# A change to a kernel

A Trainium2 kernel in Tile for eight cores. Each change is traced through the code before it is run; then its result is given, and at the end why.

## The inputs

From the reference program:

~~~python
D_MODEL = 1024
BATCH = 1
SEQ = 256
DEPTH = 2
N_MIXERS = 2
N_HEADS = 8
HEAD_DIM = D_MODEL // N_HEADS
ATTN_WIDTH = N_HEADS * HEAD_DIM
BLOCK = 256
TOPK_BLOCKS = 3
QUERY_CHUNK = 32
CONV_WIDTH = 3
D_FF = int(math.ceil((8 * D_MODEL / 3) / 256) * 256)
N_ATTN_LAYERS = (DEPTH + 1) // 2
N_CONV_LAYERS = DEPTH // 2
EPS = 1e-6
kernel_name = "hybrid_moba_shortconv_adaln"
_drawn_inputs = setup_float32
def setup_float32(seed: int = 0) -> dict:
    key = jax.random.key(0)
    ks = jax.random.split(key, 16)
    f32 = jnp.float32
    nrm = lambda k, shape, s: (jax.random.normal(k, shape, f32) * s)
    return {
        "x": nrm(ks[0], (BATCH, SEQ, D_MODEL), 1.0),
        "c": nrm(ks[1], (BATCH, D_MODEL), 1.0),
        "w_ada": nrm(ks[2], (DEPTH, D_MODEL, 6 * D_MODEL), 0.5 * D_MODEL ** -0.5),
        "b_ada": nrm(ks[3], (DEPTH, 6 * D_MODEL), 0.02),
        "norm_mix": 1.0 + nrm(ks[4], (DEPTH, D_MODEL), 0.02),
        "norm_ffn": 1.0 + nrm(ks[5], (DEPTH, D_MODEL), 0.02),
        "w_qkv": nrm(ks[6], (N_ATTN_LAYERS, D_MODEL, 3 * ATTN_WIDTH), D_MODEL ** -0.5),
        "w_o": nrm(ks[7], (N_ATTN_LAYERS, ATTN_WIDTH, D_MODEL), ATTN_WIDTH ** -0.5),
        "q_gain": 1.0 + nrm(ks[8], (N_ATTN_LAYERS, HEAD_DIM), 0.02),
        "k_gain": 1.0 + nrm(ks[9], (N_ATTN_LAYERS, HEAD_DIM), 0.02),
        "w_in": nrm(ks[10], (N_CONV_LAYERS, D_MODEL, 3 * D_MODEL), D_MODEL ** -0.5),
        "conv_w": nrm(ks[11], (N_CONV_LAYERS, CONV_WIDTH, D_MODEL), CONV_WIDTH ** -0.5),
        "w_out": nrm(ks[12], (N_CONV_LAYERS, D_MODEL, D_MODEL), D_MODEL ** -0.5),
        "w_gate_up": nrm(ks[13], (DEPTH, D_MODEL, 2 * D_FF), D_MODEL ** -0.5),
        "w_down": nrm(ks[14], (DEPTH, D_FF, D_MODEL), D_FF ** -0.5),
    }
def setup_float32(seed=0):
    import zlib
    import numpy as np
    out = dict(_drawn_inputs(seed))
    spreads = {}
    factors = {'norm_mix': 4.619, 'norm_ffn': 6.491, 'q_gain': 8.0, 'k_gain': 8.0}
    for name, (base, spread) in spreads.items():
        noise = np.random.default_rng([zlib.crc32(name.encode()), seed]).standard_normal(out[name].shape)
        drawn = base * np.exp(spread * noise) if base else spread * noise
        out[name] = __import__('jax').numpy.asarray(drawn.astype(out[name].dtype))
    for name, factor in factors.items():
        out[name] = (out[name] * factor).astype(out[name].dtype)
    return out
def setup_inputs():
    return {k: jnp.asarray(v).astype(jnp.bfloat16) for k, v in setup_float32(0).items()}
~~~

## The kernel

This version passes the check below.

~~~python
from concourse import bass, mybir
ALL = ("core_a", "core_b", "hbm")
BF = mybir.dt.bfloat16
F32 = mybir.dt.float32
AF = mybir.ActivationFunctionType
OP = mybir.AluOpType
AX = mybir.AxisListType
EPS = 1e-6
FT = (128, 128, 96)
LNEXP = "natural_log_exp_and_others"
SILU = "silu_and_others"
H = range(2)
def input_shard_spec():
    return {
        "c": (None, ALL),
        "w_ada": (None, ALL, None),
        "w_o": (None, None, ALL),
        "w_out": (None, None, ALL),
        "w_down": (None, ALL, None),
        "conv_w": (None, None, ALL),
    }
def kernel(tc, ins, outs):
    nc = tc.nc
    out = outs[0]
    with (
        tc.sbuf_pool(name="w", bufs=1) as wp,
        tc.sbuf_pool(name="a", bufs=1) as ap,
        tc.sbuf_pool(name="t", bufs=3) as tp,
        tc.sbuf_pool(name="g", bufs=6) as gp,
        tc.psum_pool(name="psA", bufs=4) as psA,
        tc.psum_pool(name="psS", bufs=2) as psS,
        tc.psum_pool(name="psT", bufs=1) as psT,
        tc.psum_pool(name="psW", bufs=1) as psW,
        tc.manual_schedule(),
    ):
        V, S, T, G, Y = nc.vector, nc.scalar, nc.tensor, nc.gpsimd, nc.sync
        def bank():
            return psA.tile([128, 512], F32, name="mm")
        def small():
            return psS.tile([128, 512], F32, name="sm")
        cT = ap.tile([128, 1], BF, name="cT")
        wada = [wp.tile([128, 2048], BF, name=f"wada{i}") for i in range(6)]
        xt = [ap.tile([128, 1024], BF, name=f"xt{h}") for h in H]
        Y.dma_start(out=cT[:], in_=ins["c"].rearrange("o p -> p o"))
        S.dma_start(out=wada[0][:], in_=ins["w_ada"][0, :, 0:2048])
        for h in H:
            Y.dma_start(out=xt[h][:], in_=ins["x"][0, h * 128 : (h + 1) * 128, :])
        epst = ap.tile([128, 1], F32, name="epst")
        V.memset(epst[:], EPS)
        onb = ap.tile([128, 512], BF, name="onb")
        V.memset(onb[:], 1.0)
        onf = ap.tile([128, 128], F32, name="onf")
        V.memset(onf[:], 1.0)
        idf = ap.tile([128, 128], F32, name="idf")
        G.memset(idf[:], 0.0)
        G.affine_select(out=idf[:], in_=idf[:], compare_op=OP.not_equal, fill=1.0, base=0,
                        pattern=[[-1, 128]], channel_multiplier=1)
        negm = ap.tile([128, 128], BF, name="negm")
        G.memset(negm[:], 0.0)
        G.affine_select(out=negm[:], in_=negm[:], compare_op=OP.is_ge, fill=-1e30, base=0,
                        pattern=[[-1, 128]], channel_multiplier=1)
        idb = ap.tile([128, 128], BF, name="idb")
        V.tensor_copy(idb[:], idf[:])
        cu = ap.tile([128, 258], BF, name="cu")
        V.memset(cu[:, 0:2], 0.0)
        vpid = V.partition_id()
        pw = psW.tile([128, 512], F32, name="warm")
        def warm(n):
            for _ in range(n):
                T.matmul(pw[:], lhsT=onb[:, 0:128], rhs=onb[:], start=True, stop=True)
        S.preload_act_table_set(LNEXP)
        prm = ap.tile([128, 128], BF, name="prm")
        prm2 = ap.tile([2, 128], BF, name="prm2")
        prm3 = ap.tile([3, 128], BF, name="prm3")
        Y.dma_start(out=prm[0:96, :], in_=ins["b_ada"].rearrange("l (m f) -> (l m) f", f=128))
        Y.dma_start(out=prm[96:112, :], in_=ins["norm_mix"].rearrange("l (m f) -> (l m) f", f=128))
        Y.dma_start(out=prm[112:128, :], in_=ins["norm_ffn"].rearrange("l (m f) -> (l m) f", f=128))
        e = ap.tile([128, 1], F32, name="e")
        S.activation(e[:], cT[:], AF.Exp, scale=-1.0)
        pid = Y.partition_id()
        wq = [wp.tile([128, 8, 128], BF, name=f"wq{c}") for c in range(3)]
        wo = wp.tile([128, 8, 128], BF, name="wo")
        gu = [[wp.tile([128, 4, 352], BF, name=f"gu{l}_{i}") for i in range(4)] for l in range(2)]
        wd = [[wp.tile([FT[j], 1024], BF, name=f"wd{l}_{j}") for j in range(3)] for l in range(2)]
        win = [wp.tile([128, 8, 128], BF, name=f"win{c}") for c in range(3)]
        wou = wp.tile([128, 8, 128], BF, name="wou")
        flow = []
        def load(dst, src, depth=5, gate=None):
            d = Y.dma_start(out=dst, in_=src)
            sync = mybir.DependencyInfo(mybir.DependencyClass.Sync, mybir.DependencyReason.DATA)
            if len(flow) >= depth:
                tc.add_manual_dep(d.ins, flow[-depth].ins.name, sync, reason="paced load")
            if gate is not None:
                tc.add_manual_dep(d.ins, gate.ins.name, sync, reason="load behind an exchange")
            flow.append(d)
        def load_gu(l, kh, **kw):
            guv = ins["w_gate_up"][l].rearrange("(k p) (c f) -> p k c f", p=128, c=2)
            for c in range(2):
                load(gu[l][c * 2 + kh][:], guv[:, kh * 4 : kh * 4 + 4, c, bass.ds(pid * 352, 352)], **kw)
        def load_wd(l, **kw):
            for j in range(3):
                load(wd[l][j][:], ins["w_down"][l, j * 128 : j * 128 + FT[j], :], **kw)
        def load_cols(dst, src, halves=(0, 1), **kw):
            for kh in halves:
                load(dst[:, kh * 4 : kh * 4 + 4, :], src[:, kh * 4 : kh * 4 + 4, :], **kw)
        def load_ada(i, **kw):
            l, q = divmod(i, 3)
            for p in range(2):
                load(wada[i][:, p * 1024 : p * 1024 + 1024],
                     ins["w_ada"][l, :, q * 2048 + p * 1024 : q * 2048 + p * 1024 + 1024], **kw)
        wqv = ins["w_qkv"][0].rearrange("(k p) (c f) -> p k c f", p=128, c=3)
        wqs = [wqv[:, :, c, bass.ds(pid * 128, 128)] for c in range(3)]
        wiv = ins["w_in"][0].rearrange("(k p) (c f) -> p k c f", p=128, c=3)
        wis = [wiv[:, :, c, bass.ds(pid * 128, 128)] for c in range(3)]
        load_cols(wq[1], wqs[1], (0,))
        ada_b = (0, 16, 48, 64)
        ada_n = (16, 32, 16, 32)
        ada_w = ((0,), (1, 2), (3,), (4, 5))
        ada_s = [ap.tile([128, n], F32, name=f"adas{i}") for i, n in enumerate(ada_n)]
        ada_r = [ap.tile([128, 8, n], F32, name=f"adar{i}") for i, n in enumerate(ada_n)]
        o_s = [ap.tile([128, 128], BF, name=f"o_s{h}") for h in H]
        o_r = [ap.tile([128, 8, 128], BF, name=f"o_r{h}") for h in H]
        xs_s = [[ap.tile([128, 128], BF, name=f"xs_s{i}_{h}") for h in H] for i in range(3)]
        xs_e = [[ap.tile([128, 8, 130], BF, name=f"xs_r{i}_{h}") for h in H] for i in range(3)]
        xs_r = [[t[:, :, 0:128] for t in p] for p in xs_e]
        sq_s = [[ap.tile([1, 128], BF, name=f"sq_s{i}_{h}") for h in H] for i in range(3)]
        sq_r = [[ap.tile([8, 128], BF, name=f"sq_r{i}_{h}") for h in H] for i in range(3)]
        z_s = [ap.tile([128, 128], BF, name=f"z_s{h}") for h in H]
        z_r = [ap.tile([128, 8, 128], BF, name=f"z_r{h}") for h in H]
        pd_s = [[ap.tile([128, 8, 128], BF, name=f"pd_s{i}_{h}") for h in H] for i in range(2)]
        pd_r = [[ap.tile([128, 8, 128], BF, name=f"pd_r{i}_{h}") for h in H] for i in range(2)]
        f_s = [ap.tile([128, 128], BF, name=f"f_s{h}") for h in H]
        f_r = [ap.tile([128, 8, 128], BF, name=f"f_r{h}") for h in H]
        shared = [*ada_r, *o_r, *sum(xs_e, []), *sum(sq_r, []), *z_r, *sum(pd_r, []), *f_r]
        with tc.collective(
            replica_groups=[list(range(8))], shared_outs=[t[:] for t in shared], sems=len(shared)
        ) as cc:
            sems = {id(t): s for t, s in zip(shared, cc.sems)}
            def bcast(tile, src, **kw):
                dst = tile[:, :, 0:128] if tile.shape[-1] == 130 else tile[:]
                sem = sems[id(tile)]
                inc = cc.remote_dma_broadcast_einops(dst, src[:], remote_sem=sem, **kw)
                cc.wait_inc(sem, inc, acquire=[dst])
                return cc.last_trigger
            def gather(tile, src):
                return bcast(tile, src, repeat="R p f -> S p R f")
            def rsq(dst, src):
                n = src.shape[-1]
                ln = tp.tile([128, 256], F32, name="ln")
                S.activation(ln[:, 0:n], src, AF.Ln, bias=epst[:])
                S.activation(dst, ln[:, 0:n], AF.Exp, scale=-0.5)
            V.tensor_scalar(e[:], e[:], 1.0, None, OP.add)
            V.reciprocal(e[:], e[:])
            scf = ap.tile([128, 1], F32, name="scf")
            V.tensor_mul(scf[:], cT[:], e[:])
            sc2 = ap.tile([128, 2], BF, name="sc2")
            V.tensor_copy(sc2[:, 0:1], scf[:])
            V.tensor_tensor(sc2[:, 1:2], scf[:], sc2[:, 0:1], OP.subtract)
            mods = ap.tile([128, 2, 6, 8], F32, name="mods")
            modsv = mods[:].rearrange("p l c k -> p (l c k)")
            prmT = ap.tile([128, 128], F32, name="prmT")
            prm2T = ap.tile([128, 2], F32, name="prm2T")
            prm3T = ap.tile([128, 3], F32, name="prm3T")
            def ada_mm(g):
                n = ada_n[g]
                ps = small()
                pv = ps[:, 0 : 2 * n].rearrange("p (m t) -> p m t", t=2)
                for m in range(n):
                    T.matmul(pv[:, m, :], lhsT=wada[ada_w[g][m // 16]][:, (m % 16) * 128 : (m % 16 + 1) * 128],
                             rhs=sc2[:], start=True, stop=True)
                return pv
            def ada_send(g, pv):
                d = V.tensor_reduce(ada_s[g][:], pv, AX.X, OP.add)
                gather(ada_r[g], ada_s[g])
                return d
            def ada_sum(g):
                V.tensor_reduce(modsv[:, ada_b[g] : ada_b[g] + ada_n[g]], ada_r[g][:].rearrange("p r m -> p m r"), AX.X, OP.add)
            def ada_bias(g):
                sl = modsv[:, ada_b[g] : ada_b[g] + ada_n[g]]
                V.tensor_add(sl, sl, prmT[:, ada_b[g] : ada_b[g] + ada_n[g]])
            def ada_recv(g):
                ada_sum(g)
                ada_bias(g)
            warm(8)
            first = ada_send(0, ada_mm(0))
            load_cols(wq[0], wqs[0], (0,), gate=first)
            for c in (1, 0):
                load_cols(wq[c], wqs[c], (1,))
            Y.dma_start(out=prm2[0:1, :], in_=ins["q_gain"][:, :])
            Y.dma_start(out=prm2[1:2, :], in_=ins["k_gain"][:, :])
            load_cols(wq[2], wqs[2])
            load_ada(1)
            load_ada(2)
            load(wo[:], ins["w_o"][0].rearrange("(p k) f -> p k f", k=8))
            Y.dma_start(out=prm3[:], in_=ins["conv_w"][0])
            load_gu(0, 0)
            guv = ins["w_gate_up"][0].rearrange("(k p) (c f) -> p k c f", p=128, c=2)
            load(gu[0][1][:], guv[:, 4:8, 0, bass.ds(pid * 352, 352)])
            wdv = [ins["w_down"][0, j * 128 : j * 128 + FT[j], :] for j in range(3)]
            for j in (2, 0):
                load(wd[0][j][:], wdv[j])
            load(gu[0][3][:, 0:2, :], guv[:, 4:6, 1, bass.ds(pid * 352, 352)])
            ms = ap.tile([128, 2], F32, name="ms")
            rt = ap.tile([128, 2], F32, name="rt")
            xTt = ap.tile([128, 8, 256], BF, name="xT")
            xT = [xTt[:, k, :] for k in range(8)]
            for h in H:
                px = psA.tile([128, 8, 128], BF, name="mm")
                for k in range(8):
                    T.transpose(px[:, k, :], xt[h][:, k * 128 : (k + 1) * 128], idb[:])
                V.tensor_copy(xTt[:, :, h * 128 : (h + 1) * 128], px[:])
                if h == 0:
                    ada_sum(0)
                junk = tp.tile([128, 1024], BF, name="junk")
                S.activation(junk[:], xt[h][:], AF.Square, scale=1.0 / 32, accum_out=ms[:, h : h + 1])
            pt = psT.tile([128, 1024], BF, name="tp")
            T.transpose(pt[:, 0:128], prm[:], idb[:])
            S.copy(prmT[:], pt[:, 0:128])
            tpid = T.partition_id()
            for h in H:
                T.transpose(pt[:, 256 + h * 128 : 384 + h * 128], xt[h][:, bass.ds(tpid * 128, 128)], idb[:])
            warm(3)
            rsq(rt[:], ms[:])
            ada_bias(0)
            s0 = ap.tile([128, 8], F32, name="s0")
            V.scalar_tensor_tensor(s0[:], mods[:, 0, 1, :], 1.0, prmT[:, 96:104], OP.add, OP.mult)
            shb = ap.tile([128, 8, 2], BF, name="shb")
            V.tensor_copy(shb[:, :, 0], mods[:, 0, 0, :])
            V.tensor_tensor(shb[:, :, 1], mods[:, 0, 0, :], shb[:, :, 0], OP.subtract)
            xh = ap.tile([128, 8, 256], BF, name="xh")
            xl = ap.tile([128, 8, 256], BF, name="xl")
            rb = ap.tile([128, 256], F32, name="rb0")
            gqk = ap.tile([128, 1], F32, name="gqk")
            gown = ap.tile([128, 4], F32, name="gown")
            pb = small()
            pbv = pb[:, 0:6].rearrange("p (c t) -> p c t", t=2)
            bq = ap.tile([128, 3], F32, name="bq")
            bqs = ap.tile([128, 2], F32, name="bqs")
            psq, psk = bank(), bank()
            dgs = [tp.tile([128, 128], F32, name="dg") for _ in H]
            def proj(k, t):
                for c, ps in ((1, psk), (0, psq)):
                    T.matmul(ps[:, 0:256], lhsT=wq[c][:, k, :], rhs=(xh, xl)[t][:, k, :],
                             start=(k == 0 and t == 0), stop=(k == 7 and t == 1))
            for k in range(8):
                S.activation(xh[:, k, :], xT[k], AF.Copy, scale=s0[:, k : k + 1])
                V.scalar_tensor_tensor(xl[:, k, :], xT[k], s0[:, k : k + 1], xh[:, k, :], OP.mult, OP.subtract)
                proj(k, 0)
                if k:
                    proj(k - 1, 1)
                if k == 2:
                    for h in H:
                        V.tensor_scalar(dgs[h][:], idf[:], rt[:, h : h + 1], None, OP.mult)
                if k == 3:
                    V.tensor_copy(
                        gown[:], prmT[:, 96:128].rearrange("p (i k) -> p i k", k=8)[:, :, bass.ds(vpid, 1)].rearrange("p i k -> p (i k)"))
                if k == 4:
                    prb = small()
                    for h in H:
                        T.matmul(prb[:, h * 128 : (h + 1) * 128], lhsT=onf[:], rhs=dgs[h][:], start=True, stop=True)
                if k == 5:
                    for c in range(2):
                        for j in range(8):
                            T.matmul(pbv[:, c, :], lhsT=wq[c][:, j, :], rhs=shb[:, j, :], start=(j == 0), stop=(j == 7))
                    T.transpose(pt[:, 128:130], prm2[:], idb[0:2, 0:2])
            proj(7, 1)
            V.tensor_copy(rb[:], prb[:, 0:256])
            V.tensor_copy(prm2T[:], pt[:, 128:130])
            V.tensor_reduce(bq[:, 0:2], pbv[:, 0:2, :], AX.X, OP.add)
            V.tensor_scalar(gqk[:], prm2T[:, 0:1], prm2T[:, 1:2], 128.0 ** -0.5, OP.mult, OP.mult)
            V.tensor_scalar(bqs[:], bq[:, 0:2], 128.0 ** -0.5, None, OP.mult)
            psv = bank()
            def value(h):
                for k in range(8):
                    T.matmul(psv[:, h * 128 : (h + 1) * 128], lhsT=xh[:, k, h * 128 : (h + 1) * 128],
                             rhs=wq[2][:, k, :], start=(k == 0), stop=(k == 7))
            value(0)
            for k in range(8):
                T.matmul(pbv[:, 2, :], lhsT=wq[2][:, k, :], rhs=shb[:, k, :], start=(k == 0), stop=(k == 7))
            tq = ap.tile([128, 256], F32, name="tq")
            tk = ap.tile([128, 256], F32, name="tk")
            sqk = ap.tile([128, 256], BF, name="sqk")
            sqq = ap.tile([128, 256], BF, name="sqq")
            V.tensor_tensor(tk[:], psk[:, 0:256], rb[:], OP.mult)
            S.activation(sqk[:], tk[:], AF.Square, scale=128.0 ** -0.5, bias=bqs[:, 1:2])
            V.tensor_tensor(tq[:], psq[:, 0:256], rb[:], OP.mult)
            S.activation(sqq[:], tq[:], AF.Square, scale=128.0 ** -0.5, bias=bqs[:, 0:1])
            V.tensor_reduce(bq[:, 2:3], pbv[:, 2:3, :], AX.X, OP.add)
            kn = ap.tile([128, 256], F32, name="kn")
            V.tensor_scalar(kn[:], tk[:], bq[:, 1:2], None, OP.add)
            qf = ap.tile([128, 256], F32, name="qf")
            V.tensor_scalar(qf[:], tq[:], bq[:, 0:1], gqk[:], OP.add, OP.mult)
            xo = [[ap.tile([128, 128], F32, name=f"xo{i}_{h}") for h in H] for i in range(4)]
            for h in H:
                V.tensor_copy(xo[0][h][:], pt[:, 256 + h * 128 : 384 + h * 128])
            pk = small()
            T.matmul(pk[:, 0:256], lhsT=onb[:, 0:128], rhs=sqk[:], start=True, stop=True)
            pq = small()
            for h in H:
                T.matmul(pq[:, h : 1 + h], lhsT=sqq[:, h * 128 : (h + 1) * 128], rhs=onb[:, 0:1], start=True, stop=True)
            ss = []
            for h in H:
                n = 128 * (h + 1)
                s = bank()
                if h:
                    T.matmul(s[:, 0:128], lhsT=qf[:, 128:256], rhs=kn[:, 0:128], start=True, stop=True)
                T.matmul(s[:, n - 128 : n], lhsT=idb[:], rhs=negm[:], start=True, stop=False)
                T.matmul(s[:, n - 128 : n], lhsT=qf[:, h * 128 : (h + 1) * 128], rhs=kn[:, n - 128 : n], start=False, stop=True)
                ss.append(s)
            value(1)
            vt = ap.tile([128, 2, 128], BF, name="vt")
            rk = ap.tile([128, 256], F32, name="rk")
            rq = ap.tile([128, 2], F32, name="rq")
            lnk = ap.tile([128, 258], F32, name="lnk")
            S.activation(lnk[:, 0:256], pk[:, 0:256], AF.Ln, bias=epst[:])
            S.activation(lnk[:, 256:258], pq[:, 0:2], AF.Ln, bias=epst[:])
            S.activation(rk[:], lnk[:, 0:256], AF.Exp, scale=-0.5)
            S.activation(rq[:], lnk[:, 256:258], AF.Exp, scale=-0.5)
            mx = ap.tile([128, 2], F32, name="mx")
            nb = ap.tile([128, 2], F32, name="nb")
            rs = ap.tile([128, 2], F32, name="rs")
            P = ap.tile([128, 2, 256], BF, name="P")
            ada1 = ada_mm(1)
            warm(1)
            sc = ap.tile([128, 2, 256], F32, name="sc")
            for h in H:
                n = 128 * (h + 1)
                V.tensor_tensor_reduce(out=sc[:, h, 0:n], in0=ss[h][:, 0:n], in1=rk[:, 0:n], scale=rq[:, h : h + 1], scalar=-3.0e38,
                                       op0=OP.mult, op1=OP.max, accum_out=mx[:, h : h + 1])
                V.tensor_scalar(nb[:, h : h + 1], mx[:, h : h + 1], -1.0, None, OP.mult)
                S.activation(P[:, h, 0:n], sc[:, h, 0:n], AF.Exp, bias=nb[:, h : h + 1], accum_out=rs[:, h : h + 1])
                S.activation(vt[:, h, :], psv[:, h * 128 : (h + 1) * 128], AF.Copy, scale=rt[:, h : h + 1])
            pT = psT.tile([128, 1024], BF, name="tp")
            PT = [tp.tile([128, 2, 128], BF, name="PT") for _ in H]
            def p_norm(h):
                n = 128 * (h + 1)
                V.tensor_scalar(P[:, h, 0:n], P[:, h, 0:n], rs[:, h : h + 1], None, OP.mult)
            def p_flip(h):
                for j in range(h + 1):
                    T.transpose(pT[:, (h + j) * 128 : (h + j + 1) * 128], P[:, h, j * 128 : (j + 1) * 128], idb[:])
                V.tensor_copy(PT[h][:, 0 : h + 1, :], pT[:, h * 128 : h * 128 + 128 * (h + 1)].rearrange("p (i t) -> p i t", t=128))
            def p_out(h):
                po = bank()
                for j in range(h + 1):
                    T.matmul(po[:, 0:128], lhsT=vt[:, j, :], rhs=PT[h][:, j, :], start=(j == 0), stop=(j == h))
                d = S.activation(o_s[h][:], po[:, 0:128], AF.Identity, bias=bq[:, 2:3])
                bcast(o_r[h], o_s[h], repeat="R (a k) f -> S (R a) k f", sizes={"k": 8})
                return d
            V.reciprocal(rs[:, 0:1], rs[:, 0:1])
            p_norm(0)
            ada_send(1, ada1)
            V.reciprocal(rs[:, 1:2], rs[:, 1:2])
            p_flip(0)
            p_norm(1)
            p_out(0)
            p_flip(1)
            o_done = p_out(1)
            wav = [ins["w_ada"][1, :, p * 1024 : p * 1024 + 1024] for p in range(2)]
            load(gu[0][3][:, 2:4, :], guv[:, 6:8, 1, bass.ds(pid * 352, 352)], gate=o_done)
            own = ap.tile([128, 12], F32, name="own")
            so = ap.tile([128, 3], F32, name="so")
            gs = ap.tile([128, 3], F32, name="gs")
            xsc = [[ap.tile([128, 128], F32, name=f"xsc{i}_{h}") for h in H] for i in range(3)]
            def own_mods(l, lo, hi):
                V.tensor_copy(own[:, l * 6 + lo : l * 6 + hi], mods[:, l, lo:hi, bass.ds(vpid, 1)].rearrange("p c k -> p (c k)"))
            def norm_prep(i, l, csh, gcol, gate):
                V.scalar_tensor_tensor(so[:, i : i + 1], own[:, l * 6 + csh + 1 : l * 6 + csh + 2], 1.0,
                                       gown[:, gcol : gcol + 1], OP.add, OP.mult)
                V.tensor_tensor(gs[:, i : i + 1], so[:, i : i + 1], own[:, gate : gate + 1], OP.mult)
                V.tensor_copy(xs_e[i][0][:, :, 128], mods[:, l, csh, :])
            def prescale(i, h):
                V.tensor_scalar(xsc[i][h][:], xo[i][h][:], so[:, i : i + 1], None, OP.mult)
            def update(i, h, ps, gate):
                sent = V.scalar_tensor_tensor(xs_s[i][h][:], ps, gs[:, i : i + 1], xsc[i][h][:], OP.mult, OP.add)
                gather(xs_e[i][h], xs_s[i][h])
                V.scalar_tensor_tensor(xo[i + 1][h][:], ps, own[:, gate : gate + 1], xo[i][h][:], OP.mult, OP.add)
                return sent
            def rows(i, h):
                sq = tp.tile([128, 128], BF, name="sq")
                S.activation(sq[:], xo[i + 1][h][:], AF.Square, scale=1.0 / 32)
                p1 = small()
                T.matmul(p1[0:1, 0:128], lhsT=onb[:, 0:1], rhs=sq[:], start=True, stop=True)
                d = S.copy(sq_s[i][h][:], p1[0:1, 0:128])
                bcast(sq_r[i][h], sq_s[i][h], repeat="R p f -> S (R p) f")
                return d
            def norm_recv(i, h):
                ps = small()
                T.matmul(ps[:, 0:128], lhsT=onb[0:8, 0:128], rhs=sq_r[i][h][:], start=True, stop=True)
                r = ap.tile([128, 1, 128], F32, name=f"rb{i}_{h}")
                rsq(r[:, 0, :], ps[:, 0:128])
                return r
            def two(r, m=128):
                return r[0:m].to_broadcast([m, 2, 128])
            def colpar(xr, w):
                ps = bank()
                for k in range(8):
                    T.matmul(ps[:, 0:128], lhsT=w[:, k, :], rhs=xr[:, k, :], start=(k == 0), stop=(k == 7))
                return ps[:, 0:128]
            def pair(ps, n, m=128):
                return ps[0:m, 0 : 2 * n].rearrange("p (c t) -> p c t", c=2)
            class Ffn:
                def __init__(self, i, l):
                    self.i, self.l = i, l
                    self.b = ap.tile([128, 3, 2], F32, name=f"bias{i}")
                    self.f = [ap.tile([128, 3, 128], BF, name=f"f{l}_{h}") for h in H]
                    self.r, self.ps, self.t, self.n, self.g, self.pd = {}, {}, {}, {}, {}, {}
                def full(self, h, j, norm=None):
                    n = 129 - h
                    ps = self.ps[h, j] = bank()
                    for c in range(2):
                        for k in range(8):
                            T.matmul(ps[0 : FT[j], c * n : (c + 1) * n],
                                     lhsT=gu[self.l][c * 2 + k // 4][:, k % 4, j * 128 : j * 128 + FT[j]],
                                     rhs=xs_e[self.i][h][:, k, 0:n], start=(k == 0), stop=(k == 7))
                        if c == 0 and norm is not None:
                            self.r[norm] = norm_recv(self.i, norm)
                def scaled(self, h, j):
                    m = FT[j]
                    pv = pair(self.ps[h, j], 129 - h, m)
                    if h == 0:
                        V.tensor_copy(self.b[0:m, j, :], pv[:, :, 128])
                    t = self.t[h, j] = gp.tile([128, 2, 128], F32, name="tg")
                    V.tensor_tensor(t[0:m], pv[:, :, 0:128], two(self.r[h], m), OP.mult)
                def gate_product(self, h, j):
                    m, t = FT[j], self.t[h, j]
                    u = gp.tile([128, 128], F32, name="gu")
                    V.tensor_scalar(u[0:m], t[0:m, 1, :], self.b[0:m, j, 1:2], None, OP.add)
                    n = self.n[h, j] = gp.tile([128, 128], F32, name="gn")
                    V.scalar_tensor_tensor(n[0:m], t[0:m, 0, :], self.b[0:m, j, 0:1], u[0:m], OP.add, OP.mult)
                def sig(self, h, j, step):
                    m = FT[j]
                    if step == 0:
                        g = self.g[h, j] = gp.tile([128, 128], F32, name="sg")
                        S.activation(g[0:m], self.t[h, j][0:m, 0, :], AF.Exp, scale=-1.0, bias=self.nb[0:m, j : j + 1])
                    else:
                        g = self.g[h, j]
                        S.activation(g[0:m], g[0:m], (None, AF.Ln, AF.Exp)[step], **(dict(bias=onf[0:m, 0:1]), dict(scale=-1.0))[step - 1])
                def neg(self, j):
                    if j == 0:
                        self.nb = ap.tile([128, 3], F32, name=f"nbias{self.i}")
                    V.tensor_scalar(self.nb[0 : FT[j], j : j + 1], self.b[0 : FT[j], j, 0:1], -1.0, None, OP.mult)
                def finish(self, h, j):
                    m = FT[j]
                    V.tensor_tensor(self.f[h][0:m, j, :], self.n[h, j][0:m], self.g[h, j][0:m], OP.mult)
                def silu(self, h, j):
                    m = FT[j]
                    g = self.g[h, j] = gp.tile([128, 128], F32, name="sg")
                    S.activation(g[0:m], self.t[h, j][0:m, 0, :], AF.Silu, bias=self.b[0:m, j, 0:1])
                def prod(self, h, j):
                    m = FT[j]
                    V.scalar_tensor_tensor(self.f[h][0:m, j, :], self.t[h, j][0:m, 1, :], self.b[0:m, j, 1:2], self.g[h, j][0:m],
                                           OP.add, OP.mult)
                def down(self, h, js):
                    for d0, n in ((0, 4), (4, 2), (6, 2)):
                        if 0 in js:
                            self.pd[h, d0] = bank()
                        ps = self.pd[h, d0]
                        for s in range(n):
                            for j in js:
                                T.matmul(ps[:, s * 128 : (s + 1) * 128], lhsT=wd[self.l][j][:, (d0 + s) * 128 : (d0 + s + 1) * 128],
                                         rhs=self.f[h][0 : FT[j], j, :], start=(j == 0 and s == 0), stop=(j == 2),
                                         skip_group_check=True)
                def ship(self, h, d0):
                    n = 4 if d0 == 0 else 2
                    pv = self.pd[h, d0][:, 0 : n * 128].rearrange("p (s t) -> p s t", s=n)
                    eng = V.tensor_copy if d0 == 4 else S.copy
                    self.sent = eng(pd_s[self.l][h][:, d0 : d0 + n, :], pv)
                    if d0 == 6:
                        bcast(pd_r[self.l][h], pd_s[self.l][h], rearrange="R p S f -> S p R f")
                def first(self, mid=lambda: None, ada=lambda: None):
                    self.full(0, 0, norm=0)
                    self.scaled(0, 0)
                    self.neg(0)
                    self.sig(0, 0, 0)
                    self.gate_product(0, 0)
                    self.sig(0, 0, 1)
                    mid()
                    self.full(0, 1)
                    self.scaled(0, 1)
                    self.neg(1)
                    self.sig(0, 1, 0)
                    self.sig(0, 0, 2)
                    self.gate_product(0, 1)
                    self.sig(0, 1, 1)
                    self.finish(0, 0)
                    self.full(0, 2)
                    self.sig(0, 1, 2)
                    self.scaled(0, 2)
                    self.neg(2)
                    self.sig(0, 2, 0)
                    ada()
                    self.finish(0, 1)
                    self.gate_product(0, 2)
                    self.sig(0, 2, 1)
                    self.sig(0, 2, 2)
                def down_first(self):
                    self.down(0, (0, 1, 2))
                    self.ship(0, 0)
                    self.ship(0, 4)
                    self.ship(0, 6)
                def down_second(self, part):
                    self.down(1, ((0, 1), (2,))[part])
            dj = [ap.tile([128, 128], BF, name=f"dj{j}") for j in range(3)]
            ada_recv(1)
            own_mods(0, 0, 6)
            norm_prep(0, 0, 3, 2, 2)
            for h in H:
                prescale(0, h)
            warm(3)
            update(0, 0, colpar(o_r[0], wo), 2)
            cB = colpar(o_r[1], wo)
            row = rows(0, 0)
            sent = update(0, 1, cB, 2)
            rows(0, 1)
            load(wada[3][:, 0:1024], wav[0], gate=row)
            load(wada[3][:, 1024:2048], wav[1])
            load(wd[0][1][:], wdv[1])
            for c in (1, 2):
                load_cols(win[c], wis[c])
            load_ada(4)
            load_ada(5)
            wouv = ins["w_out"][0].rearrange("(p k) f -> p k f", k=8)
            def ada_2():
                ada_send(2, ada_mm(2))
                p3 = psT.tile([128, 1024], BF, name="tp")
                T.transpose(p3[:, 0:3], prm3[:], idb[0:3, 0:3])
                V.tensor_copy(prm3T[:], p3[:, 0:3])
            def down_sum(h):
                ps = bank()
                for r in range(8):
                    T.matmul(ps[:, 0:128], lhsT=idb[:], rhs=pd_r[0][h][:, r, :], start=(r == 0), stop=(r == 7))
                return ps[:, 0:128]
            F0 = Ffn(0, 0)
            F0.first(ada=ada_2)
            F0.full(1, 0, norm=1)
            F0.finish(0, 2)
            F0.scaled(1, 0)
            F0.sig(1, 0, 0)
            F0.gate_product(1, 0)
            F0.sig(1, 0, 1)
            F0.down_first()
            load_cols(win[0], wis[0], gate=F0.sent)
            ada_recv(2)
            F0.sig(1, 0, 2)
            own_mods(1, 0, 2)
            norm_prep(1, 1, 0, 1, 5)
            prescale(1, 0)
            F0.full(1, 1)
            F0.finish(1, 0)
            F0.scaled(1, 1)
            F0.sig(1, 1, 0)
            F0.gate_product(1, 1)
            F0.sig(1, 1, 1)
            F0.sig(1, 1, 2)
            F0.full(1, 2)
            F0.finish(1, 1)
            sumA = down_sum(0)
            F0.scaled(1, 2)
            F0.sig(1, 2, 0)
            sent = update(1, 0, sumA, 5)
            load(wou[:], wouv, gate=sent)
            F0.sig(1, 2, 1)
            F0.gate_product(1, 2)
            F0.sig(1, 2, 2)
            F0.down_second(0)
            row = rows(1, 0)
            F0.finish(1, 2)
            F0.down_second(1)
            for d0 in (0, 4, 6):
                F0.ship(1, d0)
            guw = ins["w_gate_up"][1].rearrange("(k p) (c f) -> p k c f", p=128, c=2)
            def load_g1(i, p, gate=None):
                k = (i % 2) * 4 + p * 2
                load(gu[1][i][:, p * 2 : p * 2 + 2, :], guw[:, k : k + 2, i // 2, bass.ds(pid * 352, 352)], gate=gate)
            load_g1(0, 0)
            load_g1(0, 1)
            load_g1(2, 0)
            load_g1(2, 1)
            for j in range(3):
                V.tensor_scalar(dj[j][:], idf[:], prm3T[:, j : j + 1], None, OP.mult)
            bb = ap.tile([128, 3], F32, name="bb")
            tcu = [tp.tile([128, 2, 128], F32, name="tcu") for _ in H]
            t_u = [tp.tile([128, 128], F32, name="t_u") for _ in H]
            t_b = [tp.tile([128, 128], F32, name="t_b") for _ in H]
            pc, pcb, rbs = {}, {}, {}
            def conv_in(h, cols, norm=None):
                ps, n = bank(), 129 - h
                for i, c in enumerate(cols):
                    for k in range(8):
                        T.matmul(ps[:, i * n : (i + 1) * n], lhsT=win[c][:, k, :], rhs=xs_e[1][h][:, k, 0:n],
                                 start=(k == 0), stop=(k == 7))
                    if i == 0 and norm is not None:
                        rbs[norm] = norm_recv(1, norm)
                return ps
            def conv_mul(h):
                n = 129 - h
                if h == 0:
                    V.tensor_copy(bb[:, 1:3], pair(pc[h], n)[:, :, 128])
                V.tensor_tensor(tcu[h][:], pair(pc[h], n)[:, :, 0:128], two(rbs[h]), OP.mult)
                V.tensor_scalar(t_u[h][:], tcu[h][:, 1, :], bb[:, 2:3], None, OP.add)
            def conv_gate(h):
                o0 = h * 128
                V.scalar_tensor_tensor(cu[:, 2 + o0 : 130 + o0], tcu[h][:, 0, :], bb[:, 1:2], t_u[h][:], OP.add, OP.mult)
            def conv_b(h):
                if h == 0:
                    V.tensor_copy(bb[:, 0:1], pcb[h][:, 128:129])
                V.tensor_tensor(t_b[h][:], pcb[h][:, 0:128], rbs[h][:, 0, :], OP.mult)
            def conv_out(h):
                o0 = h * 128
                py = small()
                for j in range(3):
                    T.matmul(py[:, 0:128], lhsT=dj[j][:], rhs=cu[:, j + o0 : j + 128 + o0], start=(j == 0), stop=(j == 2))
                d = V.scalar_tensor_tensor(z_s[h][:], t_b[h][:], bb[:, 0:1], py[:, 0:128], OP.add, OP.mult)
                bcast(z_r[h], z_s[h], repeat="R (a k) f -> S (R a) k f", sizes={"k": 8})
                return d
            pc[0] = conv_in(0, (1, 2), norm=0)
            conv_mul(0)
            pcb[0] = conv_in(0, (0,))
            conv_gate(0)
            ada3 = ada_mm(3)
            conv_b(0)
            ada_send(3, ada3)
            prescale(1, 1)
            d = conv_out(0)
            load_g1(1, 0, gate=d)
            load_g1(1, 1)
            sumB = down_sum(1)
            update(1, 1, sumB, 5)
            ada_recv(3)
            rows(1, 1)
            own_mods(1, 2, 6)
            norm_prep(2, 1, 3, 3, 8)
            prescale(2, 0)
            warm(2)
            sent = update(2, 0, colpar(z_r[0], wou), 8)
            load_g1(3, 0, gate=sent)
            load_g1(3, 1)
            load_wd(1)
            pc[1] = conv_in(1, (1, 2), norm=1)
            conv_mul(1)
            pcb[1] = conv_in(1, (0,))
            conv_gate(1)
            rows(2, 0)
            conv_b(1)
            conv_out(1)
            prescale(2, 1)
            dgg = ap.tile([128, 128], BF, name="dgg")
            V.tensor_scalar(dgg[:], idf[:], own[:, 11:12], None, OP.mult)
            F1 = Ffn(2, 1)
            def out_second():
                update(2, 1, colpar(z_r[1], wou), 8)
            def rows_second():
                rows(2, 1)
            F1.first(out_second, rows_second)
            F1.full(1, 0, norm=1)
            S.preload_act_table_set(SILU)
            F1.finish(0, 2)
            F1.scaled(1, 0)
            F1.silu(1, 0)
            F1.down_first()
            F1.prod(1, 0)
            F1.full(1, 1)
            F1.scaled(1, 1)
            F1.silu(1, 1)
            F1.prod(1, 1)
            F1.full(1, 2)
            F1.scaled(1, 2)
            F1.silu(1, 2)
            F1.prod(1, 2)
            F1.down_second(0)
            F1.down_second(1)
            for d0 in (0, 4, 6):
                F1.ship(1, d0)
            pf = []
            for h in H:
                pf.append(bank())
                T.matmul(pf[h][:, 0:128], lhsT=xo[3][h][:], rhs=idf[:], start=True, stop=False)
            warm(2)
            for h in H:
                for r in range(8):
                    T.matmul(pf[h][:, 0:128], lhsT=pd_r[1][h][:, r, :], rhs=dgg[:], start=False, stop=(r == 7))
                V.tensor_copy(f_s[h][:], pf[h][:, 0:128])
                gather(f_r[h], f_s[h])
                Y.dma_start(out=out[0, h * 128 : (h + 1) * 128, :], in_=f_r[h][:].rearrange("p r f -> p (r f)"))
~~~

## The check

Each version is built for the chip and then run in the instruction-level simulator with its race detector on. The run must end, and the outputs must be finite and agree with the reference within bounds. A version can fail by a data race, a semaphore race, a deadlock, NaN or inf, wrong values, a read of memory that it has not written, or a refusal by the build. The simulator fills memory that was never written with NaN and refuses most reads of bytes that still belong to an earlier tile. Tile gives a tile its slot at its first write; tiles of one tag take their slots in the order in which the code first writes them, while other ready work may be reordered; a deadlock over slots is found when the kernel is built.

## Change 1, to the kernel above

~~~diff
--- before.py
+++ after.py
@@ -483,7 +483,7 @@
                     self.gate_product(0, 1)
                     self.sig(0, 1, 1)
                     self.finish(0, 0)
-                    self.full(0, 2)
+                    self.full(0, 2, norm=1 if self.l == 0 else None)
                     self.sig(0, 1, 2)
                     self.scaled(0, 2)
                     self.neg(2)
@@ -518,7 +518,7 @@
             for c in (1, 2):
                 load_cols(win[c], wis[c])
             load_ada(4)
-            load_ada(5)
+            load(wada[5][:, 0:1024], ins["w_ada"][1, :, 4096:5120])
             wouv = ins["w_out"][0].rearrange("(p k) f -> p k f", k=8)
             def ada_2():
                 ada_send(2, ada_mm(2))
@@ -532,42 +532,44 @@
                 return ps[:, 0:128]
             F0 = Ffn(0, 0)
             F0.first(ada=ada_2)
-            F0.full(1, 0, norm=1)
+            F0.full(1, 0)
+            F0.scaled(1, 0)
             F0.finish(0, 2)
-            F0.scaled(1, 0)
             F0.sig(1, 0, 0)
             F0.gate_product(1, 0)
             F0.sig(1, 0, 1)
+            F0.full(1, 1)
+            ada_recv(2)
+            own_mods(1, 0, 2)
+            F0.scaled(1, 1)
+            F0.sig(1, 0, 2)
+            F0.sig(1, 1, 0)
+            norm_prep(1, 1, 0, 1, 5)
+            F0.gate_product(1, 1)
             F0.down_first()
             load_cols(win[0], wis[0], gate=F0.sent)
-            ada_recv(2)
-            F0.sig(1, 0, 2)
-            own_mods(1, 0, 2)
-            norm_prep(1, 1, 0, 1, 5)
-            prescale(1, 0)
-            F0.full(1, 1)
-            F0.finish(1, 0)
-            F0.scaled(1, 1)
-            F0.sig(1, 1, 0)
-            F0.gate_product(1, 1)
             F0.sig(1, 1, 1)
             F0.sig(1, 1, 2)
+            F0.finish(1, 0)
+            prescale(1, 0)
             F0.full(1, 2)
             F0.finish(1, 1)
-            sumA = down_sum(0)
             F0.scaled(1, 2)
             F0.sig(1, 2, 0)
+            F0.down_second(0)
+            sumA = down_sum(0)
+            F0.gate_product(1, 2)
+            F0.sig(1, 2, 1)
+            F0.sig(1, 2, 2)
             sent = update(1, 0, sumA, 5)
-            load(wou[:], wouv, gate=sent)
-            F0.sig(1, 2, 1)
-            F0.gate_product(1, 2)
-            F0.sig(1, 2, 2)
-            F0.down_second(0)
-            row = rows(1, 0)
             F0.finish(1, 2)
             F0.down_second(1)
+            row = rows(1, 0)
+            load(wada[5][:, 1024:2048], ins["w_ada"][1, :, 5120:6144], gate=row)
+            load(wou[:], wouv)
             for d0 in (0, 4, 6):
                 F0.ship(1, d0)
+            warm(3)
             guw = ins["w_gate_up"][1].rearrange("(k p) (c f) -> p k c f", p=128, c=2)
             def load_g1(i, p, gate=None):
                 k = (i % 2) * 4 + p * 2
@@ -620,8 +622,8 @@
             ada3 = ada_mm(3)
             conv_b(0)
             ada_send(3, ada3)
+            d = conv_out(0)
             prescale(1, 1)
-            d = conv_out(0)
             load_g1(1, 0, gate=d)
             load_g1(1, 1)
             sumB = down_sum(1)
~~~

### Trace

1. Hunks in order.
   - `full(0, 2, norm=1 if self.l == 0 else None)`: a `norm_recv(0, 1)` (tag "sm", tag "ln", tile `rb0_1`) moves into `F0.first`.
   - `load_ada(5)` becomes a load of columns 0:1024 only.
   - The F0 tail is reordered: banks "mm", tags "tg", "gu", "gn", "sg", `ada_recv(2)`, `norm_prep`, `prescale(1, 0)`, `down_sum(0)`, `update`, `rows`. The second half of `wada[5]` and `wou` are loaded after `rows(1, 0)`, and `warm(3)` is added.
   - `conv_out(0)` moves ahead of `prescale(1, 1)`.

2. Is `r[1]` defined before every use, and once per FFN? For F0, `self.r[norm] = norm_recv(self.i, norm)` runs inside `full(0, 2)`, and `scaled(1, 0)` follows `F0.full(1, 0)`. For F1, l=1 gives None, and `F1.full(1, 0, norm=1)` remains. Tiles `rb0_1` and `rb2_1` are each made once. The sender, `rows(0, 1)`, precedes F0 on every core, so the earlier wait for `sq_r[0][1]` depends on nothing later.

3. Does the inserted matmul disturb an open accumulation? It sits after the c=0 chain ended with `stop=(k == 7)` and writes a psS bank, while `full(0, 2)` writes a psA bank. By the Trainium skill's PSUM page, `first_mm` clears bits only in its own 2 KiB bank. The c=1 chain then starts afresh in columns disjoint from c=0, whose data stay.

4. "sm" ring, 2 slots: `rows(0,1)`, `norm_recv(0,0)`, `norm_recv(0,1)`, `ada_mm(2)`, `rows(1,0)`, `norm_recv(1,0)`, `ada_mm(3)`, `py`. `ada_mm(2)` replaces `norm_recv(0,0)`, already read by its `rsq`. `rows(1,0)` replaces `norm_recv(0,1)`, read in `first`. `py` replaces `norm_recv(1,0)`, likewise read. No cycle arises.

5. "mm" ring, 4 slots, numbering from F0:
   - b1–b3 are `full(0, 0..2)`, b4 `full(1,0)`, b5 `full(1,1)`. b5 needs `scaled(0,0)`, which is done.
   - b6–b8 are `down(0)`. They need `scaled(0,1)`, `scaled(0,2)`, `scaled(1,0)`, all written earlier.
   - b9, `full(1,2)`, needs `scaled(1,1)`, which now precedes `down_first`.
   - b10–b12, `down_second(0)`, need the three ships of `down_first`.
   - b13, `down_sum(0)`, needs `scaled(1,2)`, which stands before `down_second(0)`.
   - `pc[0]` and `pcb[0]`, b14 and b15, need two of the slots of b10–b13, which `update(1,0)` and the three ships of `F0.ship(1, d0)` free, all earlier.

   Three open banks plus sumA fill exactly four, and each predecessor's reader is earlier in the code.

6. Can `down_second(0)`, open across sumA, lose its partial sums? b10–b12 and b13 are different banks; `rows` and `warm(3)` use psS and psW. `down_second(1)` has j=2, so `start` is False and it accumulates.

7. Are the FFN operands ready? `finish(1,0)` follows `sig(1,0,2)` and `gate_product(1,0)`; `finish(1,1)` follows `sig(1,1,2)` and `gate_product(1,1)`. Both precede `down_second(0)`, which reads j=0 and 1. `finish(0,2)` precedes `down_first`; `finish(1,2)` precedes `down_second(1)`. The `nb` columns are all set in `first`. Each gp tag gets six F0 tiles in six slots, and all are consumed before F1.

8. `ada_recv(2)` fills mods 48:64, after `ada_2` ran as the `ada` hook and wrote `prm3T`. `own_mods(1, 0, 2)`, `norm_prep`, `prescale(1,0)`, then `update(1,0)` keep their order. Could the VectorE wait for `ada_r[2]` ahead of `scaled(1,1)` block a peer? Every core's send precedes it, so it does not. The column-128 write of `xs_e[1][0]` is disjoint from the remote 0:128 columns and precedes `conv_in(0)`.

9. Loads: i=5 gives l=1, q=2, so columns 4096:5120 and 5120:6144 cover `wada[5]` fully. The gate `row` is `rows(1,0)`'s copy, whose chain is sumA, `update`, Square; none reads `wada[5]`, `wou` or `gu[1]`. `win[0]` is queued before the gated load. `ada_mm(3)` reads `wada[5]` after both writes in program order, and `wou` is loaded before `colpar(z_r[0], wou)`.

10. VectorE runs `update(1,0)` before `finish(1,2)`; sumA sits before `down_second(1)` on TensorE, so neither waits backward. `rows(1,0)` reads `xo[2][0]` after `update`.

11. `conv_out(0)` needs `conv_gate(0)` and `conv_b(0)`, both earlier; `prescale(1,1)` still precedes `update(1,1)`.

12. Nothing above failed. The riskiest access is sumA's bank while three down banks stay open; `F0.scaled(1, 2)`, ahead of `F0.down_second(0)`, frees its slot. The forecast is a pass.

Verdict before the run: it passes the check (chance of passing: 90 in 100).

### Result

The version passed the check.

## Why change 1 passed

A near version read memory that it had not written, or went out of bounds:

~~~text
concourse.bass_interp.WorkerFailure: Worker process crashed during simulation: 1 (exit code 1), 2 (exit code 1), 3 (exit code 1), 4 (exit code 1), 5 (exit code 1), 6 (exit code 1), 7 (exit code 1), 8 (exit code 1)
Worker 1 raised RuntimeError: Attempt to read data for sbuf tensor sq_r2_1_225 (id: 83) accessed memory that's uninitialized
(The other workers' errors are in this exception's `raised`, and on stderr.)
~~~

From that version to this one:

~~~diff
--- before.py
+++ after.py
@@ -484,5 +484,5 @@
                     self.sig(0, 1, 1)
                     self.finish(0, 0)
-                    self.full(0, 2, norm=1)
+                    self.full(0, 2, norm=1 if self.l == 0 else None)
                     self.sig(0, 1, 2)
                     self.scaled(0, 2)
@@ -655,5 +655,5 @@
                 rows(2, 1)
             F1.first(out_second, rows_second)
-            F1.full(1, 0)
+            F1.full(1, 0, norm=1)
             S.preload_act_table_set(SILU)
             F1.finish(0, 2)
~~~

The change could most easily have broken at the moved `norm_recv(1)`, which now sits inside `full(0, 2)` of the method shared by both FFNs. `norm_recv(i, 1)` reads `sq_r[i][1]`, a tile that only the broadcast in `rows(i, 1)` fills.

For F0, `rows(0, 1)` is written before `F0 = Ffn(0, 0)`. Its `cc.wait_inc(sem, inc, acquire=[dst])` therefore stands ahead of the read, and the matmul waits for the peers.

For F1, the call `F1.first(out_second, rows_second)` passes `rows(2, 1)` as the `ada` hook. `first` calls `ada()` after `full(0, 2)`, `scaled(0, 2)`, `neg(2)` and `sig(0, 2, 0)`. A read inside F1's `full(0, 2)` would precede the broadcast and its declared wait. The rule, from the tools' settled facts, is that `cc.wait_inc` executes nothing by default and holds later accesses of the acquired buffer, not those that stand before it in the code, so nothing would hold that read.

The near version, with plain `norm=1`, did exactly this. Its message reports that all eight workers crashed, and the one error that it prints, worker 1's, names `sq_r2_1` as uninitialized. The line that prevents it is `norm=1 if self.l == 0 else None`, together with `F1.full(1, 0, norm=1)`, which comes after `first` and so after `rows(2, 1)`.

On a chip. No chip run of this version is shown, and a pass in the simulator leaves that open.

The trace in hindsight. The forecast was right. Step 2 decided it: it checked that `rows(0, 1)` precedes F0, that F1 gets None, and that `F1.full(1, 0, norm=1)` remains. It did not state why F1 needs the exception, namely that `rows_second` runs after `full(0, 2)`; the last step instead named sumA's bank as the riskiest access. The recounted rings hold: two "sm" slots, four "mm" slots with b5 to b15 each freed by an earlier reader, and six tiles per gp tag. The build settles the doubts over slots, and the run, for the simulator only, those over loads and order. No step rested on left-out lines.

To carry over. When a read of a broadcast's buffer moves earlier inside a method shared by two callers, check for each caller, hooks included, that the broadcast and its `cc.wait_inc` stand in the code before the read.
